# A change to a kernel

A Trainium2 kernel in Tile. Each change is traced through the code before it is run; then its result is given, and at the end why.

## The inputs

From the reference program:

~~~python
D_MODEL = 1024
BATCH = 1
SEQ = 512
DEPTH = 2
GRID_W = 64
CTX_LEN = 256
N_MIXERS = 2
NORM_EPS = 1e-6
DN_QK_HEADS = 8
DN_V_HEADS = 16
DN_HEAD_K = 128
DN_HEAD_V = 128
DN_KEY_DIM = DN_QK_HEADS * DN_HEAD_K
DN_VAL_DIM = DN_V_HEADS * DN_HEAD_V
DN_CONV_DIM = 2 * DN_KEY_DIM + DN_VAL_DIM
DN_CONV_K = 5
DN_CHUNK = 64
DN_IN_DIM = DN_CONV_DIM + DN_VAL_DIM + 4 * DN_V_HEADS
DT_MIN = 0.001
DT_MAX = 0.1
ATT_Q_HEADS = 8
ATT_KV_HEADS = 2
ATT_HEAD_DIM = 128
ATT_Q_DIM = ATT_Q_HEADS * ATT_HEAD_DIM
ATT_KV_DIM = ATT_KV_HEADS * ATT_HEAD_DIM
ATT_IN_DIM = ATT_Q_DIM + 2 * ATT_KV_DIM + ATT_Q_DIM
ATT_BLOCK = 128
ROPE_THETA = 10000.0
N_DN_LAYERS = (DEPTH + N_MIXERS - 1) // N_MIXERS
N_ATT_LAYERS = DEPTH // N_MIXERS
F32 = jnp.float32
EPS = 1e-6
MLSTM_HEADS = 8
MLSTM_DQK = 64
MLSTM_DV = 64
MLSTM_CONV = 3
MLSTM_CHUNK = 64
DIFF_HEADS = 4
DIFF_DQK = 64
DIFF_DV = 128
ROPE_BASE = 10000.0
Q_BLOCK = 128
CONV_WIDTH = 31
D_FF = 2816
N_EXPERTS = 8
TOP_K = 2
D_FF_EXPERT = 2816
def setup_inputs(seed=0):
    out = dict(first_inputs(seed))
    for name, value in second_inputs(seed + 1).items():
        if name != "x":
            out[name + "_2"] = value
    return out
def setup_inputs(seed=0):
    import zlib
    import numpy as np
    out = dict(_drawn_inputs(seed))
    spreads = {}
    factors = {'norm_g': 3.468,
     'dn_o_norm_g': 4.094,
     'att_q_norm_g': 8.0,
     'att_k_norm_g': 8.0,
     'l0_mix_pre_g_2': 2.915,
     'l0_mlstm_norm_g_2': 4.206,
     'l0_lambda_q1_2': 3.847,
     'l0_lambda_k1_2': 6.176,
     'l0_diff_norm_g_2': 3.562,
     'l1_mix_pre_g_2': 2.953,
     'l1_mix_post_g_2': 3.311,
     'l1_conv_pw1_b_2': 5.184,
     'l1_conv_dw_b_2': 2.845,
     'l1_conv_ln_b_2': 5.838,
     'l1_conv_pw2_b_2': 4.157,
     'l1_ffn_post_g_2': 4.355}
    for name, (base, spread) in spreads.items():
        noise = np.random.default_rng([zlib.crc32(name.encode()), seed]).standard_normal(out[name].shape)
        drawn = base * np.exp(spread * noise) if base else spread * noise
        out[name] = jnp.asarray(drawn.astype(out[name].dtype))
    for name, factor in factors.items():
        out[name] = (out[name] * factor).astype(out[name].dtype)
    return out
~~~

## The kernel

This version passes the check below. Parts that the changes do not touch are left out, as marked.

~~~python
import math
from contextlib import ExitStack
import numpy as np
import concourse.bass as bass
import concourse.tile as tile
from concourse import mybir
F32 = mybir.dt.float32
F32R = mybir.dt.float32r
I32 = mybir.dt.int32
AF = mybir.ActivationFunctionType
OP = mybir.AluOpType
AX = mybir.AxisListType
PSUM = bass.MemoryType.PSUM
# ... lines 14 to 22 left out
WPR, WPB, TAIL = 2, 4, 4
# ... lines 24 to 42 left out
    return max(n for (used, _), n in best.items() if used == 1024)
# ... lines 44 to 82 left out
    same = h[:, None] == h[None, :]
# ... lines 84 to 165 left out
    def tile(self, shape, dt, name):
        i = self.n[name]
        self.n[name] = i ^ 1
        return self.pools[i // 4].tile(shape, dt, name=f"bank{i}")
class Kern:
    def __init__(self, tc, I, out, cpk, vpk, cols_v):
        self.tc, self.nc, self.I, self.out = tc, tc.nc, I, out
        self.cpk, self.vpk, self.vc = cpk, vpk, cols_v
        self.ct = {}
        self.es = ExitStack()
# ... lines 176 to 193 left out
    def copy(self, eng, out, in_, scale=None):
# ... lines 195 to 209 left out
    def bcast_row(self, vec, n):
        return bass.AP(tensor=vec.tensor, offset=vec.offset, ap=[[0, 128], [1, n]])
    def setup(self):
        nc, tc, es = self.nc, self.tc, self.es
        self.cp = es.enter_context(tc.tile_pool(name="consts", bufs=1))
# ... lines 215 to 268 left out
        I = self.I
# ... lines 270 to 272 left out
        I = self.I
# ... lines 274 to 276 left out
        I = self.I
# ... lines 278 to 280 left out
    def mods_beside(self, es, bufs):
        mp = es.enter_context(self.tc.tile_pool(name="sm", bufs=1, side="right"))
# ... lines 283 to 285 left out
    def gate_tile(self, pool, key, name):
        t = pool.tile([128, 1024], F32, name=name, bufs=1)
        self.nc.sync.dma_start(t, self.bcast_row(self.gd[key], 1024))
        return t
    def norm_T(self, pool, ps, src, rs, A, Bv, hi, lo, names=("ntr", "ntr"), xn=None):
# ... lines 291 to 293 left out
        nc.scalar.activation(xn, src, AF.Copy, scale=rs)
# ... lines 295 to 313 left out
    def phase_mods0(self):
# ... lines 315 to 322 left out
        self.gd = {}
        for k in ("ada0_2_0", "ada0_2_1", "ada1_2_0", "l0_2_0", "l0_5_0", "l1_2_0", "l1_3_0", "l1_4_0", "l1_5_0"):
            self.gd[k] = self.dram.tile([1, 1024], F32, name="gd_" + k)
# ... lines 326 to 338 left out
    def phase_dn_in(self):
        nc, tc, I = self.nc, self.tc, self.I
# ... lines 341 to 357 left out
        with tc.tile_pool(name="m0", bufs=2) as mp, tc.tile_pool(name="m0p", bufs=2, space=PSUM) as mps:
            full = mp.tile([128, 8, 768], F32, name="xt_", bufs=1)
            for t in range(6):
                xt = mp.tile([128, 1024], F32, name="xt", bufs=4)
                src = I["ctx"][0, t * 128:(t + 1) * 128] if t < 2 else I["x"][0, (t - 2) * 128:(t - 1) * 128]
                nc.scalar.dma_start(xt, src)
                rs = self.tok_norm(mp, xt, "rs0")
# ... lines 365 to 371 left out
            for _ in self.mods(mp, mps, "ada0", I["ada_w"][0], (0, 1024, 512, 1536), self.v("ada_b")[:, 0:24], I["ada_b"][0], {}, 2):
# ... lines 373 to 386 left out
        with tc.tile_pool(name="inps1", bufs=1, space=PSUM) as ps1, tc.tile_pool(name="hot", bufs=1) as hp:
# ... lines 388 to 397 left out
            nc.scalar.activation(st[:, 0:512], self.sps[0], AF.Copy)
# ... lines 399 to 406 left out
    def dn_proj(self, c0, kind):
# ... lines 408 to 424 left out
        if kind == "ab":
            sb = cv.tile([128, 768], F32, name="y")
            self.mirror(sb[64:128], pb[64:128], pa[64:128], AF.Copy)
# ... lines 428 to 437 left out
        xp = self.xps[hd % 2]
        nc.scalar.activation(xp[:, 262:774], pa, AF.Copy)
        nc.scalar.activation(xp[:, 2:258], pb, AF.Copy)
        tap = self.v("dn_conv").rearrange("p (h t) -> p h t", t=5)[:, hd, :]
        acc = cv.tile([128, 772], F32, name="acc")
        nc.scalar.activation(acc, xp[:, 0:772], AF.Copy, scale=tap[:, 0:1])
        for d in range(1, 5):
            if kind == "v" and d > 4 - VP:
                term = cv.tile([128, 772], F32, name="term")
                nc.scalar.activation(term, xp[:, d:d + 772], AF.Copy, scale=tap[:, d:d + 1])
# ... lines 448 to 473 left out
    def phase_dn_gates(self):
        nc, tc, I = self.nc, self.tc, self.I
        dp = self.dnp
        t = lambda n, sh: dp.tile(sh, F32, name=n)
        with tc.tile_pool(name="gt", bufs=1) as gp, tc.tile_pool(name="gtp", bufs=1, space=PSUM) as ps:
            al = gp.tile([128, 32], F32, name="al")
            dtb = gp.tile([128, 32], F32, name="dtb")
            nc.sync.dma_start(al, self.bcast_row(I["dn_a_log"], 32))
            nc.sync.dma_start(dtb, self.bcast_row(I["dn_dt_bias"], 32))
# ... lines 483 to 518 left out
            self.egc = t("egc", [128, 2, 6, 16])
            self.kd = t("kd", [128, 2, 6, 16])
            self.gl = t("gl", [128, 2, 2, 6, 16])
            for s in range(2):
# ... lines 523 to 526 left out
                nc.scalar.activation(f(self.egc[:, s]), p1, AF.Exp)
                nc.vector.tensor_scalar(self.negegc[:, s], self.egc[:, s], -1.0, None, op0=OP.mult)
# ... lines 529 to 536 left out
    def phase_dn_T(self):
        nc, tc = self.nc, self.tc
        self.asp = self.dram.tile([2, 6, 128, 2, 16, 64], F32, name="asp")
        es = ExitStack()
        with es:
            ps = es.enter_context(tc.tile_pool(name="tps", bufs=1, space=PSUM))
            usp = self.dram.tile([2, 6, 128, 16, 64], F32, name="usp")
            v4 = lambda a: a.rearrange("p (h t) j -> p h t j", t=2)
            ea = ExitStack()
            ta = ea.enter_context(tc.tile_pool(name="ta", bufs=1))
            As = [ta.tile([96, 2, 4, 16, 16], F32, name=f"A{s}") for s in range(2)]
            with tc.tile_pool(name="tu", bufs=1) as tu, tc.tile_pool(name="t1", bufs=2) as t2:
                Us = [tu.tile([128, 96, 16], F32, name=f"U{s}") for s in range(2)]
                for m in range(6):
# ... lines 551 to 554 left out
                    for b in range(2):
# ... lines 556 to 563 left out
                        for s in range(2):
# ... lines 565 to 573 left out
                            at = t2.tile([128, 8, 64], F32, name="at")
# ... lines 575 to 579 left out
                            for hd in range(0 if (b + s) % 2 < UW else 8):
                                nc.scalar.activation(U[:, hd], D[:, hd], AF.Copy, scale=self.W[:, s, m, 8 * b + hd:8 * b + hd + 1])
# ... lines 582 to 619 left out
            ea.close()
# ... lines 621 to 623 left out
            for s in range(2):
# ... lines 625 to 627 left out
                for q in range(4):
# ... lines 629 to 632 left out
                    for e, nm in ((0, "mev"), (1, "mod")):
                        self.copy("av"[e], Zb[:, :, 16 * e + 4 * q:16 * e + 4 * q + 4], pv, scale=self.c(nm)[:, 0:1])
# ... lines 635 to 682 left out
            for _ in rest:
                pass
    def phase_dn_scan(self, O):
        nc, tc = self.nc, self.tc
        with ExitStack() as es:
            ps = es.enter_context(tc.tile_pool(name="sps", bufs=2, space=PSUM))
            pe = es.enter_context(tc.tile_pool(name="spe", bufs=1, space=PSUM))
# ... lines 690 to 693 left out
            s2 = es.enter_context(tc.tile_pool(name="s2", bufs=2))
# ... lines 695 to 697 left out
            for n, (s, m) in enumerate(steps):
# ... lines 699 to 703 left out
                if n:
                    Km = s2.tile([128, 8, 128], F32, name="Km")
                    Qm = s2.tile([128, 8, 128], F32, name="Qm")
                    nc.sync.dma_start(Km, self.ktd[m])
                    nc.sync.dma_start(Qm, self.qtd[m])
                V = s2.tile([128, 16, 128], F32, name="V")
# ... lines 710 to 714 left out
                Kt = s2.tile([128, 8, 128], F32, name="Kt")
                nc.sync.dma_start(Kt, self.ksp[m])
                for p in range(8):
                    if p == 3:
                        next(rest, None)
                    kq = ps.tile([128, 2, 2, 128], F32, name="kq") if n else None
                    for q, X in ((0, Km), (1, Qm)) if n else ():
                        for hf in range(2):
                            d = 0 if hf == s else 1
                            rows = slice(64 * hf, 64 * hf + 64)
                            nc.tensor.matmul(kq[rows, q], X[:, p, rows], S[:, d, 2 * p:2 * p + 2, :], start=True, stop=True)
                    r = s2.tile([128, 2, 128], F32, name="r") if n else None
                    vo = ps.tile([128, 4, 128], F32, name="vo")
                    vn = s2.tile([128, 2, 128], F32, name="vn")
                    vk = s2.tile([128, 2, 128], F32, name="vk")
                    kv = [pe.tile([128, 2, 128], F32, name=f"kv{hf}") for hf in range(2)]
                    for t in range(2):
                        h = 2 * p + t
                        if n:
                            nc.vector.scalar_tensor_tensor(r[:, t], kq[:, 0, t], self.negegc[:, s, m, h:h + 1], V[:, h],
                                                           op0=OP.mult, op1=OP.add)
                        nc.tensor.matmul(vo[:, t], A[:, 1, h], r[:, t] if n else V[:, h], start=True, stop=True)
                    for t in range(2 if n else 0):
                        h = 2 * p + t
# ... lines 739 to 746 stand in the diff
                    for t in range(2):
                        h = 2 * p + t
                        nc.scalar.activation(vn[:, t], vo[:, t], AF.Copy, scale=self.W[:, s, m, h:h + 1])
                    for hf in range(2):
                        rows = slice(64 * hf, 64 * hf + 64)
                        nc.tensor.matmul(kv[hf], Kt[rows, p], vk[rows], start=True, stop=True)
                    for t in range(2):
# ... lines 754 to 762 left out
                    if n:
                        nc.vector.tensor_add(O[:, m, 2 * p:2 * p + 2], O[:, m, 2 * p:2 * p + 2], vo[:, 2:4])
                    else:
                        nc.scalar.activation(O[:, m, 2 * p:2 * p + 2], vo[:, 2:4], AF.Copy)
                    next(fin, None)
                    if s == 1:
                        fin = self.dn_finish(s2, pe, O, m, p)
                        next(fin)
            for _ in rest:
                pass
            next(fin)
    def dn_finish(self, fp, ps, O, m, p):
# ... lines 775 to 779 left out
        on = fp.tile([128, 2, 128], F32, name="on")
        for t in range(2):
            nc.scalar.activation(on[:, t], O[:, m, 2 * p + t], AF.Square, accum_out=ss[:, t:t + 1])
# ... lines 783 to 787 left out
        pt = ps.tile([128, 2, 128], F32, name="ftr", bufs=1)
        for t in range(2):
            nc.scalar.activation(on[:, t], O[:, m, 2 * p + t], AF.Copy, scale=f[:, t:t + 1])
            nc.tensor.transpose(pt[:, t], on[:, t], self.ident)
        nc.vector.tensor_tensor(O[:, m, hs], pt, z, op=OP.mult)
# ... lines 793 to 797 left out
    def load_mirror(self, eng, dst, m, cs=slice(0, 1024)):
        for rows, nm, o in self.mirror_rows(m):
            src = self.I["ctx"] if nm == "ctx" else self.I["x"]
            eng.dma_start(dst[rows], src[0, o:o + 64, cs])
    def phase_dn_out(self, O, opool):
        nc, tc, I = self.nc, self.tc, self.I
# ... lines 804 to 807 left out
        W = self.W = self.e_w.enter_context(tc.tile_pool(name="aw", bufs=2, side="right"))
        with ExitStack() as es:
            og = es.enter_context(tc.tile_pool(name="og", bufs=6))
            hp = es.enter_context(tc.tile_pool(name="oh", bufs=2, side="right"))
            pa, ps = (es.enter_context(tc.tile_pool(name=n, bufs=1, space=PSUM)) for n in ("wopa", "wops"))
# ... lines 813 to 815 left out
            for nh in range(2):
                cs = slice(512 * nh, 512 * nh + 512)
                gt = hp.tile([128, 2, 512], F32, name="gt", bufs=1)
                for r in range(2):
                    nc.sync.dma_start(gt[:, r], self.bcast_row(self.gd[f"ada0_2_{r}"][:, cs], 512))
                acc = [(pa if m < 4 else ps).tile([128, 512], F32, name=f"wacc{m}") for m in range(6)]
                def operands(kt):
                    if kt % 2 == 0:
                        wh, wl, raw = (W.tile([128, 1024], t, name=n, bufs=b) for n, t, b in (("wh", F32R, AWB), ("wl", F32R, AWB), ("raw", F32, AWR)))
                        nc.sync.dma_start(raw.rearrange("p (k n) -> p k n", k=2), w[128 * kt:128 * kt + 256, cs].rearrange("(k p) n -> p k n", p=128))
                        nc.scalar.activation(wh, raw, AF.Copy, scale=g)
# ... lines 827 to 830 left out
                    self.split(oh, ol, O[:, :, kt])
# ... lines 832 to 853 left out
                if nh:
                    u = opool.tile([128, 2, 8, 768], F32R, name="O")
                for m in range(6):
# ... lines 857 to 863 left out
                    s2 = hp.tile([128, 1], F32, name="hs2")
                    nc.gpsimd.tensor_tensor(s2, ss[:, 0, m:m + 1], ss[:, 1, m:m + 1], op=OP.add)
                    rs = self.rstd(hp, s2, 1024, 1, name="rsa")
                    xn = hp.tile([128, 1024], F32, name="xn", bufs=2)
                    for c, src in ((0, h0[:, m]), (512, h1)):
                        nc.scalar.activation(xn[:, c:c + 512], src, AF.Copy, scale=rs)
# ... lines 870 to 874 left out
    def wload(self, pool, w, r0, k, c0, n, eng=None, nm="w", scale=None, bufs=None):
        nc = self.nc
        raw = pool.tile([128, k, n], F32, name=nm + "raw", bufs=bufs)
        (eng or nc.sync).dma_start(raw, w[r0:r0 + 128 * k, c0:c0 + n].rearrange("(k p) n -> p k n", p=128))
        wh = pool.tile([128, k, n], F32R, name=nm + "h")
        wl = pool.tile([128, k, n], F32R, name=nm + "l")
        self.split(wh, wl, raw)
        return wh, wl
    def phase_att(self, u, e_u):
        nc, tc, I = self.nc, self.tc, self.I
        w_in, w_out = I["att_w_in"][0], I["att_w_out"][0]
        scale = 128.0 ** -0.5
        uh, ul = u
        es = ExitStack()
        with es:
# ... lines 890 to 898 left out
            with self.e_w:
                with tc.tile_pool(name="aw2", bufs=2) as wp, tc.tile_pool(name="awp", bufs=2, space=PSUM) as ps:
                    self.consts("att", wp)
                    grow = wp.tile([128, 2, 128], F32, name="grow", bufs=1)
                    nc.sync.dma_start(grow[:, 0], self.bcast_row(I["att_q_norm_g"], 128))
                    nc.sync.dma_start(grow[:, 1], self.bcast_row(I["att_k_norm_g"], 128))
                    tabs = []
                    rc, rs_ = (self.c(n).rearrange("p (m d) -> p m d", m=4) for n in ("rc", "rs"))
                    for i in range(2):
                        C = wp.tile([128, 4, 128], F32, name=f"C{i}", bufs=1)
                        S = wp.tile([128, 4, 128], F32, name=f"S{i}", bufs=1)
# ... lines 910 to 915 left out
                    def rope(x, nh, C, S, name):
                        a = wp.tile([128, nh, 128], F32, name=name + "a")
                        b = wp.tile([128, nh, 128], F32, name=name + "b")
# ... lines 919 to 929 left out
                    for cc in (1, 0, 2, 3, 4, 5):
                        w = load((1024, 1280, 0, 256, 512, 768)[cc])
                        for m in range(6 if cc < 2 else 4):
# ... lines 933 to 939 left out
                            ss = wp.tile([128, 2], F32, name="qs")
                            qj = wp.tile([128, 2, 128], F32, name="qj")
                            for hd in range(2):
                                nc.scalar.activation(qj[:, hd], px[:, hd], AF.Square, accum_out=ss[:, hd:hd + 1])
                            rs = self.rstd(wp, ss, 128, 2, name="qrs")
                            C, S = tabs[1 if cc == 0 else 0]
                            if m2 < 2:
                                qq = wp.tile([128, 2, 128], F32, name="qra")
# ... lines 948 to 951 left out
                            if cc == 0:
                                nc.vector.tensor_tensor(qq, qq, rs[:, :, None].to_broadcast([128, 2, 128]), op=OP.mult)
                                sl = (slice(None), slice(0, 2), slice(128 * m, 128 * m + 128))
                                dh, dl = kh, kl
                            else:
                                hq = 2 * (cc - 2)
                                nc.gpsimd.tensor_scalar(rqs[:, m, hq:hq + 2], rs, scale, None, op0=OP.mult)
# ... lines 959 to 971 left out
            e_u.close()
            e_og = ExitStack()
# ... lines 974 to 978 left out
            with tc.tile_pool(name="as", bufs=2) as sp, tc.tile_pool(name="ast", bufs=2, space=PSUM, side="right") as pq, \
                    tc.tile_pool(name="asp", bufs=2, space=PSUM) as ps, ExitStack() as em:
                rest = self.mods_l1(*self.mods_beside(em, 3))
                next(rest, None)
                for hd in range(8):
# ... lines 984 to 986 left out
                    for m in range(4):
# ... lines 988 to 1003 left out
                        nc.scalar.activation(P, P, AF.Copy, scale=li)
# ... lines 1005 to 1013 left out
                    of = sp.tile([128, 512], F32, name="of")
                    nc.vector.tensor_tensor(of, po, sz[:, hd], op=OP.mult)
                    self.split(oh[:, hd], ol[:, hd], of)
                for _ in rest:
# ... lines 1018 to 1023 left out
        self.pb = [self.e_lu.enter_context(tc.tile_pool(name="pba", bufs=1, space=PSUM, side="right")),
                   self.e_pb.enter_context(tc.tile_pool(name="pbb", bufs=1, space=PSUM))]
        with tc.tile_pool(name="wpa", bufs=2, side="right") as wpa, tc.tile_pool(name="wp", bufs=WAB) as self.wp, tc.tile_pool(name="aow", bufs=2) as mp:
            gate = self.gate_tile(mp, "ada1_2_0", "gate")
# ... lines 1028 to 1030 left out
            nc.sync.dma_start(fg, self.bcast_row(I["final_norm_g"], 1024))
            AB = {r: self.AB(self.cp, "l0", 0, 1, r, self.v("l0_mix_pre_g_2")) for r in (0, 1)}
            def done(m, acc):
                if m < 4:
# ... lines 1035 to 1037 left out
                    for nh in range(2):
                        cs = slice(512 * nh, 512 * nh + 512)
                        nc.vector.tensor_tensor(t[:, cs], acc[nh], gate[:, cs], op=OP.mult)
                        (nc.gpsimd if nh == 0 else nc.vector).tensor_tensor(t[:, cs], t[:, cs], ht[:, cs], op=OP.add)
                    rs = self.tok_norm(mp, t, "frs")
                    nc.vector.scalar_tensor_tensor(x[m], t, rs, fg, op0=OP.mult, op1=OP.mult)
# ... lines 1044 to 1046 left out
            def ctx(m):
                src = mp.tile([128, 1024], F32, name="ht")
                nc.sync.dma_start(src, I["ctx_2"][0, 128 * m:128 * m + 128])
                rs = self.tok_norm(mp, src, "rsl")
                self.norm_T(mp, lambda i: self.bank(i, (128, 4, 128)), src, rs, *AB[1], *[u[:, :, 128 * m:128 * m + 128] for u in self.lu], (2 * m + 4, 2 * m + 5))
# ... lines 1052 to 1054 left out
        e_og.close()
    def tok_norm(self, pool, src, name, junk=None):
        ss = pool.tile([128, 1], F32, name=name + "s")
        if junk is None:
            junk = pool.tile([128, 1024], F32, name="xn", bufs=self.nbx)
        self.nc.scalar.activation(junk, src, AF.Square, accum_out=ss)
        return self.rstd(pool, ss, 1024, 1, name=name)
    def phase_l0_mix(self):
        nc, tc, I = self.nc, self.tc, self.I
        w = I["l0_w_in_2"]
        with ExitStack() as es:
            mv = self.mv
            es.callback(self.e_lv.close)
# ... lines 1068 to 1077 left out
            wp = self.e_lu.enter_context(tc.tile_pool(name="lw", bufs=2))
            ps = Banks(self.pb)
            self.lwt = [self.lew] * LEB + [wp] * LWB
            run = lambda c: self.l0_tok(wp, ps, c, mv, osd, qsd, ksd, vsd)
            def tok(c):
                for _ in run(c):
                    pass
            with tc.tile_pool(name="lf", bufs=2) as wf:
# ... lines 1086 to 1089 left out
                self.l0_feat(ps, wch, 128, uh, ul, lambda pa, pb: (nc.scalar.activation(gtp[96:128, 0:256], pb[96:128], AF.Copy),
                                                                 nc.scalar.activation(gtp[96:128, 256:768], pa[96:128], AF.Copy)))
# ... lines 1092 to 1094 left out
                mg = wf.tile([128, 6, 32], F32, name="mg", bufs=1)
                grow = wf.tile([128, 32], F32, name="mgb", bufs=1)
                nc.sync.dma_start(grow, self.bcast_row(I["l0_mlstm_gate_b_2"], 32))
                nc.vector.tensor_tensor(mg, gps, grow[:, None, :].to_broadcast([128, 6, 32]), op=OP.add)
                rows = self.ml_setup(lq, wf, ps, mg)
                self.consts("l0r", wp)
# ... lines 1101 to 1177 left out
            pt = ps.tile([128, 256], F32, name="pt")
# ... lines 1179 to 1221 left out
    def ml_setup(self, keep, pool, ps, mg):
# ... lines 1223 to 1232 left out
        nc.scalar.activation(e, e, AF.Exp, scale=-1.0)
# ... lines 1234 to 1305 left out
        gd = t1("mgd", [128, 2, 4, 8])
# ... lines 1307 to 1311 left out
        nc.scalar.activation(gd, gd, AF.Exp, scale=-1.0)
        return Mr, off, gd
    def l0_mlstm(self, es, hm, mqh, mql, mkh, mkl, mv, Mr, off, gd, osd):
        nc, tc = self.nc, self.tc
        if True:
            p2 = es.enter_context(tc.tile_pool(name="ml2", bufs=2, side="right"))
            ps = es.enter_context(tc.tile_pool(name="mlp", bufs=1, space=PSUM))
            self.moe_begin(p2)
            if True:
# ... lines 1321 to 1331 left out
                for h in range(8):
# ... lines 1333 to 1341 left out
                    W = [p2.tile([128, 18, 128], F32, name="mW", bufs=MWB) for d in range(2)]
# ... lines 1343 to 1378 left out
            for t in range(4):
# ... lines 1380 to 1386 left out
                rs = self.rstd(p2, ss, 64, 8, name="mrs")
                nc.vector.tensor_tensor(v, v, rs[:, :, None].to_broadcast([128, 8, 64]), op=OP.mult)
                nc.vector.tensor_mul(hm[:, t, 0:512], hm[:, t, 0:512], o)
    def l0_diff(self, es, hm, qsd, ksd, vsd):
        nc, tc, I = self.nc, self.tc, self.I
        scale = 0.125
        if True:
            p1 = es.enter_context(tc.tile_pool(name="dp1", bufs=1))
            p2 = es.enter_context(tc.tile_pool(name="dp2", bufs=2))
# ... lines 1396 to 1398 left out
            for i, n in enumerate(("q1", "k1", "q2", "k2")):
                nc.sync.dma_start(lv[:, i], self.bcast_row(I[f"l0_lambda_{n}_2"], 64))
# ... lines 1401 to 1407 left out
            for h in range(4):
# ... lines 1409 to 1417 left out
                for t in range(4):
# ... lines 1419 to 1452 left out
                    rs = self.rstd(p2, ss, 128, 1, name="drs")
                    nc.gpsimd.tensor_tensor(rs, rs, r0, op=OP.mult)
                    nc.scalar.activation(hm[:, t, 512 + 128 * h:512 + 128 * h + 128], po, AF.Copy, scale=rs)
                    yield
    def out_resid(self, wp, acc, x, g, m, t=None):
        nc = self.nc
        s2 = wp.tile([128, 2], F32, name="ors", bufs=2)
        if t is None:
            t = wp.tile([128, 1024], F32, name="xn", bufs=self.nbx)
        halves = [slice(0, 512), slice(512, 1024)]
        for nh, cs in enumerate(halves):
            nc.scalar.activation(t[:, cs], acc[nh], AF.Square, accum_out=s2[:, nh:nh + 1])
        ss = wp.tile([128, 1], F32, name="orss", bufs=2)
        nc.gpsimd.tensor_tensor(ss, s2[:, 0:1], s2[:, 1:2], op=OP.add)
        rs = self.rstd(wp, ss, 1024, 1, name="orr")
        for nh, cs in enumerate(halves):
            nc.vector.scalar_tensor_tensor(t[:, cs], acc[nh], rs, g[:, cs], op0=OP.mult, op1=OP.mult)
# ... lines 1470 to 1472 left out
    def wtile(self, src, n, scale=None, raws=None, pool=None):
        nc = self.nc
        wh = (pool or self.wp).tile([128, 1024], F32R, name="wh")
        wl = (pool or self.wp).tile([128, 1024], F32R, name="wl")
        raw = (raws or self.wp).tile([128, 1024], F32, name="raw", bufs=WAR if raws else WPR)
# ... lines 1478 to 1480 left out
        else:
            nc.scalar.activation(wh, raw, AF.Copy, scale=scale)
            nc.vector.scalar_tensor_tensor(wl, raw, scale, wh, op0=OP.mult, op1=OP.subtract)
        return [t.rearrange("p (k n) -> p k n", n=n) for t in (wh, wl)]
    def lat_step(self, mp, x, m, A, Bv, dst):
        xn = mp.tile([128, 1024], F32, name="xn", bufs=self.nbx)
        rs = self.tok_norm(mp, x, "rsn", xn)
        self.norm_T(mp, lambda i: self.bank(i, (128, 4, 128)), x, rs, A, Bv, *dst, (2 * m, 2 * m + 1), xn)
# ... lines 1489 to 1510 left out
    def l0_out(self, hm, x2):
        nc, tc, I = self.nc, self.tc, self.I
        with ExitStack() as es:
            op_ = es.enter_context(tc.tile_pool(name="lo", bufs=1))
            self.wp = es.enter_context(tc.tile_pool(name="wp", bufs=WPB))
            mp = es.enter_context(tc.tile_pool(name="ltm", bufs=2))
            hh = op_.tile([128, 8, 512], F32R, name="lhh")
            hl = op_.tile([128, 8, 512], F32R, name="lhl")
            gate = self.gate_tile(op_, "l0_2_0", "lgate")
# ... lines 1520 to 1532 left out
            def done(m, acc):
                if m < 4:
                    self.out_resid(mp, acc, x2, gate, m)
# ... lines 1536 to 1559 left out
    def phase_ffn(self, x):
        nc, tc, I = self.nc, self.tc, self.I
        w1, w3, w2 = I["l0_ffn_w1_2"], I["l0_ffn_w3_2"], I["l0_ffn_w2_2"]
        with ExitStack() as es:
            gp = es.enter_context(tc.tile_pool(name="fg", bufs=1))
            gh = gp.tile([128, 22, 512], F32R, name="gh")
            gl = gp.tile([128, 22, 512], F32R, name="gl")
            gate = self.gate_tile(gp, "l0_5_0", "fgate")
# ... lines 1568 to 1577 left out
            mp = es.enter_context(tc.tile_pool(name="ltm", bufs=2, side="right"))
            self.u = [self.up.tile([128, 8, 512], F32R, name=n) for n in ("uh", "ul")]
            A, Bv = self.AB(self.cp, "l1", 0, 1, 0, self.v("l1_mix_pre_g_2"))
            def done(m, acc):
                if m < 4:
                    self.out_resid(mp, acc, x, gate, m)
# ... lines 1584 to 1586 left out
    def phase_conv(self, x):
        nc, tc, I = self.nc, self.tc, self.I
        mo = self.mo
        mo["A"], mo["B"] = self.AB(self.cp, "l1", 3, 4, 0, self.v("l1_ffn_pre_g_2"))
        hxd = [self.dram.tile([128, 544], F32, name=f"chx{b}") for b in range(8)]
        with ExitStack() as es:
# ... lines 1593 to 1596 left out
            nc.scalar.activation(bh, row, AF.Copy)
# ... lines 1598 to 1600 left out
            op_ = es.enter_context(tc.tile_pool(name="cout", bufs=2))
            gate = self.gate_tile(op_, "l1_2_0", "cgate")
            rw = op_.tile([128, 8, 8], F32, name="rwa", bufs=1)
            nc.vector.tensor_tensor(rw, mo["rw"], mo["A"][:, :, None].to_broadcast([128, 8, 8]), op=OP.mult)
            br = wo.tile([2, 128], F32R, name="cbo", bufs=1)
            nc.scalar.activation(br, row[:, 0:128], AF.Copy, scale=0.0, bias=1.0)
            with tc.tile_pool(name="cc", bufs=1) as cp:
# ... lines 1608 to 1615 left out
                def taps(b, hf):
# ... lines 1617 to 1620 left out
                    x4 = cp.tile([128, 4, n, w], F32, name="cx4", bufs=2)
                    for j in range(4):
                        for i in range(n):
                            o = 1 + j + (384 * i if hf else 128)
                            nc.sync.dma_start(x4[32 * j:32 * j + 32, :, i], hxd[b][:, o:o + w].rearrange("(q c) t -> c q t", q=4))
                    p = self.bank(4 + (b + hf) % 2, (128, 256))
                    for g in range(8):
                        r = 128 if g < 7 else 96
                        for q in range(4):
                            nc.tensor.matmul(p[32 * q:32 * q + 32], wt[0:r, q, g], x4[0:r, q, :, 4 * g:4 * g + w - 28], start=g == 0, stop=g == 7)
# ... lines 1631 to 1635 left out
                def slow(b, h):
                    tap = self.v("l1_dwc").rearrange("p (b t) -> p b t", t=31)[:, b]
                    acc = cp.tile([128, 512], F32, name="cacc", bufs=1)
                    nc.scalar.activation(acc, h[:, 1:513], AF.Copy, scale=tap[:, 0:1])
# ... lines 1640 to 1649 left out
                def means(n):
                    for b, hf in [lag.pop(0) for _ in range(n)]:
# ... lines 1652 to 1685 left out
                def norm(hf):
# ... lines 1687 to 1690 left out
                    nc.scalar.activation(row, mu[hf][0][0:1, 0:256], AF.Copy)
# ... lines 1692 to 1697 left out
                    rs = self.bank((7, 3)[hf])
                    var = rs[:, 0:2]
# ... lines 1700 to 1710 left out
                    for m in range(2):
                        nc.tensor.matmul(rs[:, 256 + 128 * m:384 + 128 * m], one, dg[m], start=True, stop=True)
                    rstd = rs[:, None, 256:512]
# ... lines 1714 to 1756 left out
                for m in (2, 3):
                    self.out_resid(op_, res[m][1], x, gate, m, ts[:, m - 2])
            ol = es.enter_context(tc.tile_pool(name="coul", bufs=2))
            rows = [self.gate_tile(ol, f"l1_{i}_0", f"mrow{i}") for i in (4, 3)]
            rs4 = op_.tile([128, 4], F32, name="rs4", bufs=1)
            lg = None
            for m in (2, 3, 0, 1):
                b0, acc = res[m] if m > 1 else pw2(m)
                if m < 2:
                    self.out_resid(ol, acc, x, gate, m)
                nc.sync.dma_start(mo["x"][:, m], x[:, m])
                xt = ol.tile([128, 8, 128], F32, name="xfull")
                for b in range(2):
                    pt = self.bank(b0 + b, (128, 4, 128))
                    for k in range(4):
                        q = 4 * b + k
                        nc.tensor.transpose(pt[:, k], x[:, m, 128 * q:128 * q + 128], self.ident)
                    self.copy("va"[b], xt[:, 4 * b:4 * b + 4], pt)
                if lg is None:
                    lg = self.bank(b0, (128, 5, 8))
                    for k in range(8):
                        nc.tensor.matmul(lg[:, 4], mo["B"][:, k:k + 1].to_broadcast([128, 128]), mo["rw"][:, k], start=k == 0, stop=k == 7)
                for k in range(8):
                    nc.tensor.matmul(lg[:, m], xt[:, k], rw[:, k], start=k == 0, stop=k == 7)
                un = ol.tile([128, 1024], F32, name="un")
                rs = self.tok_norm(ol, x[:, m], "rsm", un)
                nc.gpsimd.tensor_copy(rs4[:, m:m + 1], rs)
                nc.vector.scalar_tensor_tensor(un, x[:, m], rs, rows[0], op0=OP.mult, op1=OP.mult)
# ... lines 1785 to 1787 left out
                nc.sync.dma_start(mo["u"][128 * m:128 * m + 128], un)
            c0 = ol.tile([128, 8], F32, name="lg0", bufs=1)
            nc.vector.tensor_copy(c0, lg[:, 4])
            for m in range(4):
                nc.vector.scalar_tensor_tensor(mo["L"][:, m], lg[:, m], rs4[:, m:m + 1], c0, op0=OP.mult, op1=OP.add)
    def wload2(self, pool, src, n, split=True):
        nc = self.nc
        raw = pool.tile([128, 2048], F32, name="mraw", bufs=self.nraw)
        ld = nc.sync.dma_start(raw.rearrange("p (k n) -> p k n", n=n), src)
        self.nload += 1
        if self.nload == 3:
            self.tc.add_manual_dep(ld.ins, self.gathered, mybir.DependencyInfo(
                mybir.DependencyClass.Sync, mybir.DependencyReason.DATA), reason="the first expert's tokens come first")
        w = [raw]
        if split:
            w += [pool.tile([128, 2048], F32R, name=nm, bufs=4) for nm in ("mwh", "mwl")]
            lo = self.split(w[1], w[2], raw)
            if self.nload <= 2:
                self.tc.add_manual_dep(lo.ins, self.mo["slots"], mybir.DependencyInfo(
                    mybir.DependencyClass.NoSync, mybir.DependencyReason.DATA), reason="the first expert's slots come first")
        return [t.rearrange("p (k n) -> p k n", n=n) for t in w]
    def moe_begin(self, pool):
        nc, tc, I = self.nc, self.tc, self.I
        dt = lambda sh, n, d=F32: self.dram.tile(sh, d, name=n)
        cp = self.cp
        self.mo = mo = {"u": dt([512, 1024], "mu_"), "tab": dt([BASES[8] + 128 * NOV, 3], "mtab", I32),
                        "y": dt([640, 1024], "mya"), "x": dt([128, 4, 1024], "mx4"),
                        "first": cp.tile([128, 2, 3], I32, name="mo_f"), "ids": cp.tile([128, 16], I32, name="mo_t"),
                        "L": cp.tile([128, 4, 8], F32, name="mo_L"), "rw": cp.tile([128, 8, 8], F32, name="mo_rw")}
        nc.scalar.dma_start(mo["tab"], self.cpk["slots"])
        nc.sync.dma_start(mo["rw"], I["l1_router_w_2"].rearrange("(k p) e -> p k e", p=128))
        self.consts("moe", cp)
        z = pool.tile([128, 512], F32, name="mee", bufs=3)
        nc.gpsimd.memset(z, 0.0)
        for b in range(5):
            for nh in range(2):
                nc.scalar.dma_start(mo["y"][128 * b:128 * b + 128, 512 * nh:512 * nh + 512], z)
    def moe_route(self, rp, xp, ps, tabd):
        nc, tc = self.nc, self.tc
        mo = self.mo
# ... lines 1828 to 1831 left out
        L = mo["L"]
# ... lines 1833 to 1861 left out
        pt = ps.tile([128, 4, 8], F32, name="magB")
# ... lines 1863 to 1888 left out
        V.tensor_copy(mo["ids"][:, 0:8], tabf)
# ... lines 1890 to 1901 left out
        ohs = [xp.tile([128, 4, 256], F32, name="mxi") for _ in range(2)]
# ... lines 1903 to 1912 left out
        mo["slots"] = V.tensor_copy(ff, ft[:, :, 0:3]).ins.name
        tb = mo["first"]
# ... lines 1915 to 1947 left out
        slot = rp.tile([128, 2, 4], I32, name="slot", bufs=1)
        V.tensor_copy(slot, sf)
        st = []
        for m in range(4):
            for i in range(2):
                st.append(nc.gpsimd.indirect_dma_start(
                    out=tabd, out_offset=bass.IndirectOffsetOnAxis(ap=slot[:, i, m:m + 1], axis=0),
# ... lines 1955 to 1970 left out
        V.tensor_copy(mo["ids"][:, 8:16], tabf)
        yield
    def moe_in(self, xp, ps, pt, src, blocks, src_table=True):
# ... lines 1974 to 1983 left out
        for n, rows in blocks:
# ... lines 1985 to 1990 left out
            xi = xp.tile([128, 1024], F32, name="mxi")
# ... lines 1992 to 2007 left out
    def moe_put(self, dst, blk, y):
        n, si, _ = blk
        self.nc.gpsimd.indirect_dma_start(out=dst, out_offset=bass.IndirectOffsetOnAxis(ap=si, axis=0),
                                          in_=y[:n], in_offset=None, compute_op=OP.add)
    def moe_ws(self, pools, W, hl, dst, acc_h):
        nc = self.nc
        xp, wp, yp, ps, pt = pools
        hi, lo, _, blocks = hl
        acc = [[yp.tile([128, 512], F32, name=f"my{2 * b + nh}") for nh in range(2)] for b in range(2)]
        def flush(c, gh, gl):
            _, wh, wl = self.wload2(wp, W[2][256 * c:256 * c + 256].rearrange("(k p) n -> p k n", p=128), 1024)
# ... lines 2019 to 2026 left out
        for c in range(11):
            w1, w3 = (self.wload2(wp, W[i][:, 256 * c:256 * c + 256].rearrange("(k p) n -> p k n", p=128), 256) for i in (0, 1))
# ... lines 2029 to 2045 left out
        for b in range(2):
            y = xp.tile([128, 1024], F32, name="mxi")
# ... lines 2048 to 2050 left out
    def moe_ts(self, pools, W, hl, dst, acc_h):
        nc = self.nc
        xp, wp, yp, ps, pt = pools
# ... lines 2054 to 2065 left out
        def flush(c, nk, gh, gl, gf):
            for s in range(nk // 2):
                o = 512 * c + 256 * s
                w = self.wload2(wp, W[2][o:o + 256].rearrange("(k p) n -> p k n", p=128), 1024, full)
# ... lines 2070 to 2080 left out
        for c in range(6):
# ... lines 2082 to 2089 left out
            for k0 in range(0, 8, ks):
                w1, w3 = (self.wload2(wp, W[i][128 * k0:128 * (k0 + ks), 512 * c:512 * c + n].rearrange("(k p) n -> p k n", p=128), n, full)
# ... lines 2092 to 2126 left out
        if full:
            y = xp.tile([128, 1024], F32, name="mxi")
            for nh in range(2):
                self.copy("av"[nh], y[:, 512 * nh:512 * nh + 512], acc[nh], scale=blocks[0][2])
            self.moe_put(dst, blocks[0], y)
        if r:
            y = xp.tile([128, 1024], F32, name="mxi")
            g = blocks[-1][2]
            n = 1024 // parts
            self.copy("a", y[0:r, 0:n], ach[0:r, 0:n], scale=g)
            for q in range(1, parts):
                self.copy("v", y[0:r, n * q:n * q + n], ach[r * q:r * q + r, 0:n])
            self.copy("a", y[0:r, n:], y[0:r, n:], scale=g)
            self.moe_put(dst, blocks[-1], y)
    def phase_moe(self, e_x):
        nc, tc, mo = self.nc, self.tc, self.mo
        ud, tabd, ya, x4, tab = (mo[n] for n in ("u", "tab", "y", "x", "ids"))
        e_x.close()
        with tc.tile_pool(name="mxp", bufs=2) as xp, tc.tile_pool(name="mwp", bufs=2) as wp, \
                tc.tile_pool(name="myp", bufs=1, space=PSUM) as yp, tc.tile_pool(name="mps", bufs=1, space=PSUM) as ps, \
                tc.tile_pool(name="mpt", bufs=1, space=PSUM) as pt:
            self.nraw = 8
            self.nload, self.gathered = 0, None
            pools = (xp, wp, yp, ps, pt)
            sp = (mybir.EngineType.SP,)
            why = "an expert's number, from a comparison of ranks"
            def weights(col):
                eid = nc.values_load(col, engines=sp, min_val=0, max_val=7, skip_runtime_bounds_check_because=why)
                return [self.I[f"l1_moe_w{i}_2"][bass.ds(eid, 1)].rearrange("o a n -> (o a) n") for i in (1, 3, 2)]
            def rows(r):
                return [(min(128, CAPS[r] - o), tabd[BASES[r] + o:min(BASES[r] + o + 128, BASES[r + 1])]) for o in range(0, CAPS[r], 128)]
            feed = lambda j: [self.moe_in(xp, ps, pt, ud, rows(r)) for r in TURNS[j]] if j < len(TURNS) else None
            with tc.tile_pool(name="rt", bufs=1) as rp:
                route = self.moe_route(rp, xp, ps, tabd)
                next(route)
                hl = [self.moe_in(xp, ps, pt, ud, [(128, mo["first"][:, b]) for b in range(2)], False)]
                next(route)
            for j, turn in enumerate(TURNS):
                run = self.moe_ws if CAPS[turn[0]] == 256 else self.moe_ts
                going = [run(pools, weights(tab[0:1, r:r + 1]), hl[i], ya, ("my2", "my3")[i]) for i, r in enumerate(turn)]
                while going:
                    for i, g in enumerate(list(going)):
                        at = next(g, None)
                        if at is None:
# ... lines 2171 to 2192 stand in the diff
        tc = self.tc
        self.setup()
        self.dram = self.es.enter_context(tc.tile_pool(name="dram", bufs=1, space=bass.MemoryType.DRAM))
        self.phase_mods0()
        e_o, e_x, self.e_w = ExitStack(), ExitStack(), ExitStack()
        self.e_lv, self.e_pb = ExitStack(), ExitStack()
        self.e_lu, self.e_hm = ExitStack(), ExitStack()
        right = lambda e, n: e.enter_context(tc.tile_pool(name=n, bufs=1, side="right"))
        with tc.tile_pool(name="dnp", bufs=1) as self.dnp:
            self.consts("dn", self.dnp)
            with ExitStack() as self.e_in:
# ... lines 2204 to 2207 left out
            O = opool.tile([128, 6, 16, 128], F32, name="O")
            self.phase_dn_scan(O)
        u = self.phase_dn_out(O, opool)
        self.phase_att(u, e_o)
        self.nbx = 2
        hm = self.phase_l0_mix()
        x = right(e_x, "xp").tile([128, 4, 1024], F32, name="x")
        self.nc.sync.dma_start(x, self.xsp.rearrange("m p d -> p m d"))
        with tc.tile_pool(name="up", bufs=1, side="right") as self.up, tc.tile_pool(name="pb", bufs=1, space=PSUM) as pb:
            self.pb = [pb, pb]
            self.l0_out(hm, x)
            self.e_hm.close()
            with tc.tile_pool(name="wp", bufs=WPB) as self.wp:
                self.phase_ffn(x)
                self.phase_conv(x)
        self.phase_moe(e_x)
        self.es.close()
INPUTS = [
    "x", "c", "ctx", "c_ctx", "norm_g", "ada_w", "ada_b", "dn_w_in", "dn_conv_w", "dn_a_log", "dn_dt_bias",
    "dn_o_norm_g", "dn_w_out", "att_w_in", "att_q_norm_g", "att_k_norm_g", "att_w_out", "final_norm_g", "c_2",
    "ctx_2", "c_ctx_2", "l0_mod_w_2", "l0_mod_b_2", "l0_mix_pre_g_2", "l0_mix_post_g_2", "l0_w_in_2",
    "l0_mlstm_gate_b_2", "l0_mlstm_conv_w_2", "l0_mlstm_norm_g_2", "l0_lambda_q1_2", "l0_lambda_k1_2",
    "l0_lambda_q2_2", "l0_lambda_k2_2", "l0_diff_norm_g_2", "l0_w_out_2", "l0_ffn_pre_g_2",
    "l0_ffn_post_g_2", "l0_ffn_w1_2", "l0_ffn_w3_2", "l0_ffn_w2_2", "l1_mod_w_2", "l1_mod_b_2",
    "l1_mix_pre_g_2", "l1_mix_post_g_2", "l1_conv_pw1_w_2", "l1_conv_pw1_b_2", "l1_conv_dw_w_2",
    "l1_conv_dw_b_2", "l1_conv_ln_g_2", "l1_conv_ln_b_2", "l1_conv_pw2_w_2", "l1_conv_pw2_b_2",
# ... lines 2234 to 2251 left out
    I = {n: given(n, a) for n, a in inputs.items() if n not in PACKED or n in ROWS}
# ... lines 2253 to 2259 left out
~~~

## The check

Each version is built for the chip and then run in the instruction-level simulator with its race detector on. The run must end, and the outputs must be finite and agree with the reference within bounds. A version can fail by a data race, a semaphore race, a deadlock, NaN or inf, wrong values, a read of memory that it has not written, or a refusal by the build. The simulator fills memory that was never written with NaN and refuses most reads of bytes that still belong to an earlier tile. Tile gives a tile its slot at its first write; tiles of one tag take their slots in the order in which the code first writes them, while other ready work may be reordered; a deadlock over slots is found when the kernel is built.

## Change 1, to the kernel above

~~~diff
--- before.py
+++ after.py
@@ -739,8 +739,10 @@
                         if s == 0:
                             nc.scalar.activation(O[:, m, h], kq[:, 1, t], AF.Copy, scale=self.egc[:, s, m, h:h + 1])
                         else:
-                            nc.vector.scalar_tensor_tensor(O[:, m, h], kq[:, 1, t], self.egc[:, s, m, h:h + 1], O[:, m, h],
-                                                           op0=OP.mult, op1=OP.add)
+                            oq = s2.tile([128, 2, 128], F32, name="oq") if t == 0 else oq
+                            nc.scalar.activation(oq[:, t], kq[:, 1, t], AF.Copy, scale=self.egc[:, s, m, h:h + 1])
+                            if t:
+                                nc.gpsimd.tensor_add(O[:, m, 2 * p:2 * p + 2], O[:, m, 2 * p:2 * p + 2], oq)
                     for t in range(2):
                         h = 2 * p + t
                         nc.scalar.activation(vk[:, t], vo[:, t], AF.Copy, scale=self.kd[:, s, m, h:h + 1])
@@ -2171,22 +2173,26 @@
                             going.remove(g)
                         elif at and g is going[-1]:
                             hl = feed(j + 1)
+            big = lambda: wp.tile([128, 2048], F32, name="mraw", bufs=self.nraw).rearrange("p (k n) -> p k n", n=1024)
+            gate = big()[:, 0]
+            nc.sync.dma_start(gate, self.bcast_row(self.gd["l1_5_0"], 1024))
+            xt = [big() for _ in range(2)]
+            for i in range(2):
+                nc.sync.dma_start(xt[i], x4[:, 2 * i:2 * i + 2])
             nov = nc.values_load(tab[0:1, 15:16], min_val=0, max_val=NOV,
                                  skip_runtime_bounds_check_because="the counts sum to 1024, and none is above 512")
             with tc.For_i(0, nov, 1) as it:
                 hl = self.moe_in(xp, ps, pt, ud, [(128, tabd[bass.ds(BASES[8] + it * 128, 128)])])
                 for _ in self.moe_ts(pools, weights(tab[0:1, bass.ds(it + 8, 1)]), hl, ya, "my2"):
                     pass
-        with tc.tile_pool(name="me", bufs=2) as ep:
-            gate = self.gate_tile(ep, "l1_5_0", "mgate")
             for m in range(4):
-                y = ep.tile([128, 1024], F32, name="ye", bufs=4)
-                xt = ep.tile([128, 1024], F32, name="xe", bufs=4)
-                nc.sync.dma_start(xt, x4[:, m])
+                if m % 2 == 0:
+                    yt = big()
+                y = yt[:, m % 2]
                 nc.sync.dma_start(y, ya[128 * m:128 * m + 128])
-                rs = self.tok_norm(ep, y, "rse")
+                rs = self.tok_norm(xp, y, "rse", xp.tile([128, 1024], F32, name="mxi"))
                 nc.vector.scalar_tensor_tensor(y, y, rs, gate, op0=OP.mult, op1=OP.mult)
-                nc.vector.tensor_add(y, y, xt)
+                nc.vector.tensor_add(y, y, xt[m // 2][:, m % 2])
                 for rows, o in ((slice(0, 64), 64 * m), (slice(64, 128), 64 * (7 - m))):
                     nc.scalar.dma_start(self.out[0, o:o + 64], y[rows])
     def run(self):
~~~

### Trace

1. The diff in order.
 - Scan, `s == 1` branch: the vector multiply-add into `O[:, m, h]` becomes a scalar-engine scaled copy from PSUM `kq[:, 1, t]` into a new tag `oq` of pool `s2` ([128, 2, 128] F32, 2 slots), followed at `t == 1` by one `nc.gpsimd.tensor_add` over both heads.
 - MoE before the loop: `big()` takes tiles of tag `mraw` (8 slots of 8 KiB). One holds `gate`, two hold `xt`, filled by DMA from `gd["l1_5_0"]` and `x4`.
 - MoE tail: pool `me` is removed. `yt` comes from `mraw`, the junk tile from tag `mxi`, and the statistics from `xp`. The tail now runs inside the MoE pools.

2. `oq` for its first, middle and last trips. `oq = s2.tile(...) if t == 0 else oq` runs in `for t in range(2 if n else 0)`. At `p = 0`, `t = 0` a tile is made and `oq[:, 0]` is written. At `t = 1` the name keeps that tile, `oq[:, 1]` is written, and the add reads both halves, so all 256 columns are written before the read. At `p = 1` the second slot is taken. At `p = 2` the first slot comes back, which needs the `p = 0` add to be finished. That add waits only on two copies and on the older contents of `O`. The last trip, `p = 7`, is the same. No instruction waits on a later one.

3. Does the add name the right heads? `h = 2 * p + t`, so `2 * p:2 * p + 2` is exactly the pair; at `p = 7` it is 14:16 of 16. The shapes are [128, 2, 128] on all three operands. The scale `self.egc[:, s, m, h:h + 1]` is [128, 1], with `egc` made as [128, 2, 6, 16]. The arithmetic is still product, then sum.

4. Are the operands legal? The Trainium skill's PSUM page says that GpSimd cannot touch PSUM. `O` and `oq` both lie in SBUF; only the scalar copy reads `kq`, and ScalarE may read PSUM. The kernel already uses float `nc.gpsimd.tensor_tensor` with `OP.add`; `tensor_add` is the same elementwise add under a helper name that the printed code uses on vector. No hardware rule is broken.

5. Who else touches `kq` and `O` nearby? `kq` is 2·2·128·4 = 2048 bytes, one bank. The vector engine reads `kq[:, 0, t]` and the scalar engine now reads `kq[:, 1, t]`, which could be a collision between two readers. Both are accesses to one PSUM tile, and Tile serializes two engines on a bank. That ordering existed already in the `s == 0` branch, where the same scalar read happens. On `O`, the next instruction is `nc.vector.tensor_add(O[...], O[...], vo[:, 2:4])`, which overlaps the GpSimd output; Tile records the dependency and adds a semaphore. `dn_finish` follows that vector add. For `s == 1`, the old form also read `O` from the earlier pass, so the same earlier writer serves.

6. Space in `s2`: 1 KiB × 2 slots = 2 KiB per partition. The total cannot be formed because the other pools' lines are left out.

7. `big()` shapes. [128, 2048] viewed with n = 1024 is [128, 2, 1024]. `gate` is `[:, 0]`, [128, 1024], and `bcast_row(..., 1024)` gives [[0, 128], [1, 1024]], which matches. `x4` is [128, 4, 1024]; slices 0:2 and 2:4 match `xt[0]` and `xt[1]`. For m = 0, 1, 2, 3 the later operand is `xt[0][:, 0]`, `xt[0][:, 1]`, `xt[1][:, 0]`, `xt[1][:, 1]`, which is column block m. `mo["x"][:, m]` is stored for all four m in `phase_conv`, so each byte has a writer. The unused half of the gate tile is never read.

8. Do three held slots starve the loop? `gate` and `xt` live from before `For_i` to the tail, leaving 8 − 3 = 5 `mraw` slots. Slots are taken from a free pool, so a held slot does not have to be the next one used. In the loop each pass takes one block of 128 rows. `wload2` with `split` frees `raw` once `self.split(w[1], w[2], raw)` has run. For n = 512 a 2048-wide raw holds 4 k-tiles, so a step takes two raws. Each split needs `mwh`/`mwl` slots, whose counts are unchanged and whose holders are older matmuls. Even if the raws are used directly, two per step fit in five. Lines 2054 to 2126 are partly left out, but no printed line holds six raws at once.

9. Slot order at the edges. The three DMAs come after all static experts' loads in code order, so they wait only on older raws being released. `yt` takes a fourth slot after the loop at m = 0 and a fifth at m = 2; all loop raws are done by then. Each `yt` is first written by the `y` DMA, and its second half is written at m = 1 (at m = 3 for the second tile) before it is read. No cycle appears.

10. Ordering of `ya`. The loads of `y` remain after the loop in code, and `moe_put` accumulates into the same DRAM tile `ya`. Tile tracks that tile, so the full completion of the accumulates precedes the load. Moving `x4` and `gd` earlier is harmless: the loop writes neither. Removing pool `me` drops no wait that these data edges lack.

11. The loop's semaphore reset could lose a wait on `gate`, whose reader comes after the loop. Tile drains and places all-engine barriers around resets, and generates all waits itself, so a load begun before the loop is covered.

12. Junk and statistics. `tok_norm(xp, y, "rse", junk)` takes the junk branch, so `nbx` is not consulted. The `mxi` tiles are 1024 F32 (`[128, 4, 256]` equals that), 2 slots; each junk tile is released after its Square. New names `rses` and whatever `rstd` makes are [128, 1] statistics, small growth. `y` is squared, then scaled in place by vector, then `xt` is added and both row ranges stored; these are chained on `y`.

13. Python names: `for rows, o in ...` rebinds `rows`, which `feed` calls. The last `feed` call lies in the TURNS loop, before it. This closes.

14. Weighing: the riskiest new access is the `mraw` tiles held across `For_i`. It closes on five remaining free slots against raws that are released at their split. The scan change closes through Tile's edges on `O` and `kq`. The remaining doubt is unprinted space in the scan, where only 2 KiB is added. The forecast is a pass.

Verdict before the run: it passes the check (chance of passing: 85 in 100).

### Result

The version deadlocked.

~~~text
DeadlockException: Deadlock detected!
Tile mraw_33368 (needed by I-33327, BassTileLoopBlock from kernel.py::2184) is waiting for a slot of tag 'mraw' (without tag= or offset=, a tile's tag is its name) of pool 'mwp' (bufs=8); only 3 of that tag's slots are held (by mraw_33314, mraw_33316, mraw_33317), but this control-flow block can't start until as many are free as its body uses.
If the tiles on a line above must be live at the same time, raise bufs= for their tag or give some of them another tag.
  line 2262, in kernel: with tile.TileContext(nc, schedule_with_timeline_sim=True) as tc:
~~~

## Why change 1 failed

Another version passed the same check. Against the failing version (the hunks that bear on the fault; 3 others are left out):

~~~diff
--- before.py
+++ after.py
@@ -2140,13 +2139,12 @@
                 self.copy("v", y[0:r, n * q:n * q + n], ach[r * q:r * q + r, 0:n])
             self.copy("a", y[0:r, n:], y[0:r, n:], scale=g)
             self.moe_put(dst, blocks[-1], y)
-    def phase_moe(self, e_x):
+    def phase_moe(self, x):
         nc, tc, mo = self.nc, self.tc, self.mo
-        ud, tabd, ya, x4, tab = (mo[n] for n in ("u", "tab", "y", "x", "ids"))
-        e_x.close()
+        ud, tabd, ya, tab = (mo[n] for n in ("u", "tab", "y", "ids"))
         with tc.tile_pool(name="mxp", bufs=2) as xp, tc.tile_pool(name="mwp", bufs=2) as wp, \
                 tc.tile_pool(name="myp", bufs=1, space=PSUM) as yp, tc.tile_pool(name="mps", bufs=1, space=PSUM) as ps, \
-                tc.tile_pool(name="mpt", bufs=1, space=PSUM) as pt:
+                tc.tile_pool(name="mpt", bufs=1, space=PSUM) as pt, ExitStack() as es:
             self.nraw = 8
             self.nload, self.gathered = 0, None
             pools = (xp, wp, yp, ps, pt)
@@ -2163,6 +2161,7 @@
                 next(route)
                 hl = [self.moe_in(xp, ps, pt, ud, [(128, mo["first"][:, b]) for b in range(2)], False)]
                 next(route)
+            gate = self.gate_tile(es.enter_context(tc.tile_pool(name="mg", bufs=1)), "l1_5_0", "mgate")
             for j, turn in enumerate(TURNS):
                 run = self.moe_ws if CAPS[turn[0]] == 256 else self.moe_ts
                 going = [run(pools, weights(tab[0:1, r:r + 1]), hl[i], ya, ("my2", "my3")[i]) for i, r in enumerate(turn)]
@@ -2173,12 +2172,6 @@
                             going.remove(g)
                         elif at and g is going[-1]:
                             hl = feed(j + 1)
-            big = lambda: wp.tile([128, 2048], F32, name="mraw", bufs=self.nraw).rearrange("p (k n) -> p k n", n=1024)
-            gate = big()[:, 0]
-            nc.sync.dma_start(gate, self.bcast_row(self.gd["l1_5_0"], 1024))
-            xt = [big() for _ in range(2)]
-            for i in range(2):
-                nc.sync.dma_start(xt[i], x4[:, 2 * i:2 * i + 2])
             nov = nc.values_load(tab[0:1, 15:16], min_val=0, max_val=NOV,
                                  skip_runtime_bounds_check_because="the counts sum to 1024, and none is above 512")
             with tc.For_i(0, nov, 1) as it:
@@ -2186,13 +2179,11 @@
                 for _ in self.moe_ts(pools, weights(tab[0:1, bass.ds(it + 8, 1)]), hl, ya, "my2"):
                     pass
             for m in range(4):
-                if m % 2 == 0:
-                    yt = big()
-                y = yt[:, m % 2]
+                y = wp.tile([128, 2048], F32, name="mraw", bufs=self.nraw)[:, 0:1024]
                 nc.sync.dma_start(y, ya[128 * m:128 * m + 128])
                 rs = self.tok_norm(xp, y, "rse", xp.tile([128, 1024], F32, name="mxi"))
                 nc.vector.scalar_tensor_tensor(y, y, rs, gate, op0=OP.mult, op1=OP.mult)
-                nc.vector.tensor_add(y, y, xt[m // 2][:, m % 2])
+                nc.vector.tensor_add(y, y, x[:, m])
                 for rows, o in ((slice(0, 64), 64 * m), (slice(64, 128), 64 * (7 - m))):
                     nc.scalar.dma_start(self.out[0, o:o + 64], y[rows])
     def run(self):
@@ -2226,7 +2217,8 @@
             with tc.tile_pool(name="wp", bufs=WPB) as self.wp:
                 self.phase_ffn(x)
                 self.phase_conv(x)
-        self.phase_moe(e_x)
+        self.phase_moe(x)
+        e_x.close()
         self.es.close()
 INPUTS = [
     "x", "c", "ctx", "c_ctx", "norm_g", "ada_w", "ada_b", "dn_w_in", "dn_conv_w", "dn_a_log", "dn_dt_bias",
~~~

The added block takes three tiles of tag `mraw`: one for `gate = big()[:, 0]` and two for `xt = [big() for _ in range(2)]`. Their DMAs write them before `with tc.For_i(0, nov, 1) as it:`, so each holds a slot from then on. Their only readers, the `scalar_tensor_tensor` with `gate` and the `tensor_add` with `xt[m // 2]`, come after the loop and work on `y`, loaded from the `ya` that the loop accumulates into, so no slot is released before it.

With `self.nraw = 8`, 8 − 3 = 5 slots are free. The message gives the rule: the block "can't start until as many are free as its body uses". So the body's demand exceeds five. It is likely all eight, because `moe_ts` runs `for c in range(6)` with at least `w1` and `w3` each time, 12 or more `mraw` tiles. The loop waits for the slots, their readers wait for the loop, and the build stops.

The repair cures this. `gate` goes into its own pool `mg`, `big` and `xt` disappear, `x` stays in SBUF and is read as `x[:, m]` with `e_x.close()` after `phase_moe`, and the tail's `mraw` tiles are first written after the loop. `phase_moe` no longer takes `x4`, which follows from keeping `x`.

On a chip. The build stops while the instructions are being ordered, so no program exists and nothing reaches a chip.

The trace in hindsight. Step 8 found the place and asked the right question, then closed it with "Even if the raws are used directly, two per step fit in five" and "no printed line holds six raws at once". It assumed that loop tiles draw slots one by one as they would in straight code. The message shows that the block reserves its whole need before it starts. The printed code gave the warning: three held tiles whose readers follow the loop, `self.nraw = 8`, and a body that calls `wload2` at least twelve times under `for c in range(6)`, enough to use every slot of the tag.

Step 9's "No cycle appears" is false for the same reason: it looked at the edges as ordinary code. Step 11 considered the loop only for semaphore waits, and step 14 ranked these tiles as the riskiest access but closed them on the same five slots. The scan findings of steps 2 to 5 are not contradicted; the message does not concern that code, and the hunks shown of the repair do not touch it.

To carry over. When a change holds tiles of a tag across a `For_i` whose body draws from the same tag, compare the free slots with all the slots that the body uses, not with those live at one moment. The loop starts only when that many are free, and readers that wait for the loop cannot release the held ones.
